# A change to a kernel

A Trainium2 kernel in raw Bass. Each change is traced through the code before it is run; then its result is given, and at the end why.

## The inputs

From the reference program:

~~~python
D_MODEL = 1024
BATCH = 1
SEQ = 1024
DEPTH = 2
DEC_BATCH = 8
DEC_SEQ = 8
PAST_LEN = 8192
PAGE_SIZE = 128
N_AB_LAYERS = (DEPTH + 1) // 2
N_CD_LAYERS = DEPTH // 2
D_A = D_MODEL // 2
CONV_A = 3
N_HEADS_B = 8
NOPE_DIM = 64
ROPE_DIM = 32
V_DIM = 64
Q_RANK = 384
KV_RANK = 256
ROPE_THETA = 10000.0
Q_BLOCK = 128
D_C = D_MODEL // 2
CONV_C = 31
D_D = D_MODEL // 2
G_D = 8
CHUNK = 128
D_FF = ((8 * D_MODEL // 3 + 255) // 256) * 256
D_IN_AB = 3 * D_A + Q_RANK + KV_RANK + ROPE_DIM
D_MIX_AB = D_A + N_HEADS_B * V_DIM
D_IN_CD = 2 * D_C + 2 * D_D
D_MIX_CD = D_C + D_D
EPS = 1e-6
NEG_INF = -1e30
SCALE_B = (NOPE_DIM + ROPE_DIM) ** -0.5
kernel_name = 'hybrid_shortconv_mla_conformer_gmlp_step'
~~~

The reference program's inputs, by name, type and shape:

~~~text
x_prompt: float32 [1, 1024, 1024]
x_sample: float32 [8, 8, 1024]
cache_ckv: float32 [1, 640, 128, 256]
cache_kpe: float32 [1, 640, 128, 32]
state_conv_a: float32 [1, 8, 2, 512]
state_conv_c: float32 [1, 8, 30, 512]
page_table: int32 [8, 64]
c_prompt: float32 [1, 1024]
c_sample: float32 [8, 1024]
w_mod: float32 [2, 1024, 6144]
b_mod: float32 [2, 6144]
norm_mix_pre: float32 [2, 1024]
norm_mix_post: float32 [2, 1024]
norm_ffn_pre: float32 [2, 1024]
norm_ffn_post: float32 [2, 1024]
w_in_ab: float32 [1, 1024, 2208]
conv_a_w: float32 [1, 3, 512]
q_norm: float32 [1, 384]
w_q_up: float32 [1, 384, 768]
kv_norm: float32 [1, 256]
w_kv_up: float32 [1, 256, 1024]
w_out_ab: float32 [1, 1024, 1024]
w_in_cd: float32 [1, 1024, 2048]
conv_c_w: float32 [1, 31, 512]
conv_c_b: float32 [1, 512]
ln_c_g: float32 [1, 512]
ln_c_b: float32 [1, 512]
ln_v_g: float32 [1, 512]
ln_v_b: float32 [1, 512]
w_spatial: float32 [1, 8, 128, 128]
b_spatial: float32 [1, 8, 128]
w_out_cd: float32 [1, 1024, 1024]
w_ffn_gate: float32 [2, 1024, 2816]
w_ffn_up: float32 [2, 1024, 2816]
w_ffn_down: float32 [2, 2816, 1024]
~~~

## The kernel

This version passes the check below. Parts that the changes do not touch are left out, as marked.

~~~python
from contextlib import ExitStack
import numpy as np
import concourse.bass as bass
from concourse import mybir
ALU = mybir.AluOpType
ACT = mybir.ActivationFunctionType
AX = mybir.AxisListType
F32 = mybir.dt.float32
F32R = mybir.dt.float32r
I32 = mybir.dt.int32
ds = bass.ds
P = 128
D = 1024
KD = D // P
NPR = 1024
NB, NT = 8, 8
NSA = NB * NT
T = NPR + NSA
# ... lines 19 to 21 left out
NH, NOPE, ROPE, VD = 8, 64, 32, 64
QR, KR = 384, 256
# ... lines 24 to 36 left out
G4 = 4
NPAIR = NB // 2
HALF_PAGE = PAGE // 2
NG = HALF_PAGE // G4
NQK = 4
# ... lines 42 to 50 left out
    def __init__(self, eng, sem, base=0):
        self.eng, self.sem, self.base, self.n = eng, sem, base, 0
# ... lines 53 to 117 left out
def sems(nc, cm, *names):
    made = [nc.alloc_semaphore(f"{n}_{nc.next_id()}") for n in names]
    cm.owned += made
    return made
def tile(nc, cm, name, shape, dt=F32, side="left"):
    return cm.enter_context(nc.sbuf_tensor(f"{name}_{nc.next_id()}", shape, dt, side=side))
# ... lines 124 to 127 left out
        ins = pe.matmul(c.ps[32 * q:32 * q + 32, bank, 0:Q], c.ones[:, 0:32], sq[:, q * Q:(q + 1) * Q],
                        start=start, stop=stop, skip_group_check=True)
# ... lines 130 to 132 left out
        ins = pe.matmul(c.ps[:, bank + q, 0:Q], c.first_rows[32 * q:32 * q + 32, :], packed[32 * q:32 * q + 32, :],
                        start=True, stop=True)
    return ins
class Stream:
    def __init__(self, c, cm, K, KM=P):
# ... lines 138 to 141 left out
        self.loaded = sems(nc, cm, "w_loaded0", "w_loaded1")
        self.hi_done = sems(nc, cm, "w_hi0", "w_hi1")
        self.lo_done = sems(nc, cm, "w_lo0", "w_lo1")
        self.computed, self.emptied, self.passed = sems(nc, cm, "computed", "emptied", "passed")
    def set(self, u):
        return self.c.ps[:, 4 * u:4 * u + 4, 0:Q]
    def load(self, sp, u, turn, src, m=P):
        sp.wait_ge(self.lo_done[u], turn + 1)
        apart(sp, self.passed)
        sp.dma_start(self.raw[u][:, :, 0:m], src).then_inc(self.loaded[u], 16)
    def hi(self, act, u, turn, n, m=P):
        act.wait_ge(self.loaded[u], 16 * turn + 16)
        act.wait_ge(self.computed, n + 1)
        act.activation(self.w[u][:, 0, :, 0:m], self.raw[u][:, :, 0:m], ACT.Copy).then_inc(self.hi_done[u], 1)
    def lo(self, pool, u, turn, m=P):
        pool.wait_ge(self.hi_done[u], turn + 1)
# ... lines 158 to 167 left out
    def products(self, pe, u, turn, n, HS, m=P):
        pe.wait_ge(self.lo_done[u], turn + 2)
        pe.wait_ge(self.emptied, n + 1)
        three_pass(pe, self.c.ps, 4 * u, self.w[u], HS, self.K, 0, m).then_inc(self.computed, 1)
def three_pass(pe, ps, bank, w, HS, K, col, m, k0=0, k1=None):
# ... lines 173 to 182 left out
NSLOT, NRAW = 6, 2
# ... lines 184 to 213 left out
def stage_tail(c, HS, l, w_out, spill, nxt, out, ring, split, w_ahead):
# ... lines 215 to 221 left out
    with Stage(nc) as cm:
# ... lines 223 to 228 left out
        slots = [w[u][:, :, :] for u in range(NSLOT)]
# ... lines 230 to 237 left out
        w_in = sems(nc, cm, *[f"w_in{u}" for u in range(NRAW + 1)])
        x_in = sems(nc, cm, "x_in0", "x_in1")
# ... lines 240 to 243 left out
        (w_hi, w_lo, computed, freed_act, freed_dve, y_squared, y_added, y_summed, y_root, y_inv, scaled, x_added, x_squared,
         x_acc, x_summed, x_root, x_inv, h_made, h_hi, h_lo, s_step, x_stored) = sems(
            nc, cm, "w_hi", "w_lo", "computed", "freed_act", "freed_dve", "y_squared", "y_added", "y_summed", "y_root", "y_inv",
            "scaled", "x_added", "x_squared", "x_acc", "x_summed", "x_root", "x_inv", "h_made", "h_hi", "h_lo", "s_step", "x_stored")
        sig_done, gated, hid_hi, hid_lo, y_set, f_squared, f_taken, turned, o_copied = sems(
            nc, cm, "sig_done", "gated", "hid_hi", "hid_lo", "y_set", "f_squared", "f_taken", "turned", "o_copied")
        o_out = sems(nc, cm, *[f"o_out{u}" for u in range(4)])
        in_hi, in_lo = sems(nc, cm, "in_hi", "in_lo")
        a_in = sems(nc, cm, "ahead_in0", "ahead_in1")
        a_hi, a_lo, ahead_done, n_lo = sems(nc, cm, "ahead_hi", "ahead_lo", "ahead_done", "next_lo")
        ahead_slot, ahead_raw = CD_SLOT[0:2], sg[:, 0:KD * P]
        sp_passed, = sems(nc, cm, "sp_passed")
# ... lines 256 to 271 left out
        def src(t):
# ... lines 273 to 294 left out
        def turn_out(pe, t):
# ... lines 296 to 305 left out
            ins.then_inc(turned, 1)
        def copy_out(eng, t):
            n = P if t < NTO - 1 else NSA
            eng.wait_ge(turned, t + 1)
# ... lines 310 to 319 left out
        def _(sp):
# ... lines 321 to 324 left out
            def early_load(t):
# ... lines 326 to 329 left out
                sp.dma_start(view(u, 0), src(t)).then_inc(w_in[u], 16)
# ... lines 331 to 513 left out
        def _(act):
            def to_hi(t, slot, u, turn, done):
                if done is not None:
                    act.wait_ge(computed, done)
                act.wait_ge(w_in[u], 16 * turn + 16)
                act.activation(slots[slot][:, 0, :], raw[u][:, :], ACT.Copy).then_inc(w_hi, 1)
            def early_hi(t):
                to_hi(t, early_slot(t), early_raw[t], early_turn[t], U.mix(early_slot(t), 3) + 1 if t >= KD else None)
            def empty(d, q):
# ... lines 523 to 537 left out
                else:
                    act.activation(Y[:, d, 3 * Q:NPR], bank(n)[:, 0:QP], ACT.Copy, scale=g)
                    act.activation(Y[:, d, NPR:T], bank(n)[:, QP:Q], ACT.Copy).then_inc(freed_act, 1)
# ... lines 541 to 589 left out
            def samples_high(p):
                act.wait_ge(s_step, 4 * p + 4)
                act.activation(HS[:, 0, :, NPR:T], hs, ACT.Copy).then_inc(h_hi, 1)
# ... lines 593 to 699 left out
            def ahead_high(u):
                act.wait_ge(a_in[u], 16)
                act.activation(slots[ahead_slot[u]][:, 0, :], ahead_raw, ACT.Copy).then_inc(a_hi, 1)
# ... lines 703 to 1116 left out
MW = 512
NPANEL = 2 * 6 * D // MW
NFIRST = 4
# ... lines 1120 to 1123 left out
        ins = pe.matmul(c.ps[CP * kk:CP * kk + CP, bank, :], c.cpad[:, k0 + kk, :], panel[:, kk, :], start=start, stop=stop,
                        skip_group_check=True)
# ... lines 1126 to 1128 left out
def stage_begin(c, X, spill, x_spilled):
    nc = c.nc
    with Stage(nc) as cm:
# ... lines 1132 to 1139 left out
        XT = NPR // P
# ... lines 1141 to 1148 left out
        c_in, par_in, ones_set, sig, act_in, c_turned, c_set, page_set, par_turned, par_set, rows_set = sems(
            nc, cm, "c_in", "par_in", "ones_set", "sig", "silu_c", "c_turned", "c_set", "page_set", "par_turned", "par_set",
            "rows_set")
        x_in = sems(nc, cm, "x_in0", "x_in1", "x_in2", "x_in3", "xs_in")
        w_in = sems(nc, cm, "w_in0", "w_in1")
        p_in = sems(nc, cm, *[f"panel_in{u}" for u in range(NFIRST)])
        (x_turned, x_set, squared, rooted, inverse, spread_set, spread_made, w_hi, w_lo, p_made, p_copied, p_turned, p_summed,
         p_set) = sems(
# ... lines 1157 to 1161 left out
        for r0, src in ((R_MIXPRE, c.norm_mix_pre), (R_MIXPOST, c.norm_mix_post),
                        (R_FFNPRE, c.norm_ffn_pre), (R_FFNPOST, c.norm_ffn_post),
                        (R_QN, c.q_norm), (R_KVN, c.kv_norm), (R_CB, c.conv_c_b),
                        (R_LG, c.ln_c_g), (R_LB, c.ln_c_b), (R_VG, c.ln_v_g), (R_VB, c.ln_v_b)):
# ... lines 1166 to 1175 left out
        def _(sp):
# ... lines 1177 to 1179 left out
            for t, r0, src in par:
                sp.dma_start(nat[r0:r0 + src.shape[0], t, :], src).then_inc(par_in, 16)
# ... lines 1182 to 1186 left out
            for u in range(2):
                sp.dma_start(panel[u], w_cols(c.w_mod[0], u * MW, MW)).then_inc(p_in[u], 16)
# ... lines 1189 to 1193 left out
            sp.dma_start(panel[2], w_cols(c.w_mod[0], 2 * MW, MW)).then_inc(p_in[2], 16)
            sp.wait_ge(squared, XT + 1)
            sp.dma_start(panel[3], w_cols(c.w_mod[0], 3 * MW, MW)).then_inc(p_in[3], 16)
# ... lines 1197 to 1208 left out
        def _(act):
            for v in range(4):
                src = c.x_prompt[0, v * 2 * P:(v + 1) * 2 * P, :].rearrange("(t p) d -> p t d", p=P)
                act.dma_start(x_nat[:, 2 * v:2 * v + 2, :], src).then_inc(x_in[v], 16)
# ... lines 1213 to 1215 left out
            for t in range(XT + 1):
# ... lines 1217 to 1220 left out
                src = x_nat[:, t, :] if t < XT else xs_nat[:, :]
# ... lines 1222 to 1243 left out
        def _(pe):
            pe.wait_ge(c_in, 48)
            for t in range(XT + 1):
# ... lines 1247 to 1250 left out
                for k in range(KD):
                    src = x_nat[:, t, k * P:(k + 1) * P] if t < XT else xs_nat[:, k * P:(k + 1) * P]
# ... lines 1253 to 1273 left out
            def panel_sum(i):
                pe.wait_ge(p_in[i], 16)
# ... lines 1276 to 1355 left out
def stage_front(c, HS, ya, cq, ckv, kq, tab, ctok, spill, x_spilled):
# ... lines 1357 to 1377 left out
    with Stage(nc) as cm:
# ... lines 1379 to 1392 left out
        w_in = sems(nc, cm, "w_in0", "w_in1")
        pan_in = sems(nc, cm, "panel_in0", "panel_in1")
        t_out = sems(nc, cm, "tokens_out0", "tokens_out1")
        (w_hi, w_lo, h_made, h_hi, h_lo, s_step, computed, freed_act, freed_dve, squared, added, summed, rooted, inverse,
         normed, kpe_set, swapped, sin_set, rope_step, tok_turned, tok_copied, x_out, tables) = sems(
# ... lines 1398 to 1401 left out
        (p_half, p_copied, p_turned, p_summed, p_set, conv_step, last_set, last_turned, last_out, stored) = sems(
# ... lines 1403 to 1417 left out
        def _(sp):
# ... lines 1419 to 1423 left out
            def load_panel(h):
# ... lines 1425 to 1428 left out
                src = c.w_mod[l].rearrange("(k p) n -> p k n", p=P)[:, 4 * (h % 2):4 * (h % 2) + 4, col:col + MW]
                sp.dma_start(pan[h % 2][:, :, :], src).then_inc(pan_in[h % 2], 16)
# ... lines 1431 to 1461 left out
        def _(pe):
# ... lines 1463 to 1492 left out
            def turn_tokens(t):
# ... lines 1494 to 1501 left out
                pe.transpose(c.ps[0:n, 5, 2 * P:2 * P + ROPE], kq[64:96, t * P:t * P + n],
# ... lines 1503 to 1535 left out
        def _(act):
# ... lines 1537 to 1550 left out
            def empty(n):
# ... lines 1552 to 1554 left out
                if kind in ("cq", "ckv"):
                    width = QR if kind == "cq" else KR
# ... lines 1557 to 1568 left out
                elif kind == "kpe":
# ... lines 1570 to 1586 left out
            def copy_tokens(t):
# ... lines 1588 to 1592 left out
                act.activation(dst, c.ps[0:n, 5, 0:KR], ACT.Copy).then_inc(tok_copied, 1)
                act.activation(kt[t % 2][0:n, :], c.ps[0:n, 5, KR:KR + ROPE], ACT.Copy).then_inc(tok_copied, 1)
# ... lines 1595 to 1599 left out
            for n in range(N + 2):
# ... lines 1601 to 1606 left out
                if n < N:
# ... lines 1608 to 1611 left out
                    if n == 11:
                        act.wait_ge(s_step, 3)
                        act.activation(HS[:, 0, :, NPR:T], hs, ACT.Copy).then_inc(h_hi, 1)
# ... lines 1615 to 1651 left out
        def _(dve):
# ... lines 1653 to 1672 left out
            def make_samples():
                step = Link(dve, s_step)
                step(dve.tensor_tensor(hs, X[:, :, NPR:T], rs[:, NPR:T].unsqueeze(1).broadcast_to([P, KD, NSA]), ALU.mult))
# ... lines 1676 to 1679 left out
                dve.tensor_tensor(HS[:, 1, :, NPR:T], hs, HS[:, 0, :, NPR:T].bitcast(F32), ALU.subtract).then_inc(h_lo, 1)
# ... lines 1681 to 1684 left out
            def norm(src, k, row, j):
                dve.wait_ge(inverse, 4 * j + 4)
                dve.scalar_tensor_tensor(out=src[:, k, :], in0=src[:, k, :], scalar=c.par[:, 1, row + k:row + k + 1],
# ... lines 1688 to 1773 left out
            dve.wait_ge(last_turned, 1)
            dve.tensor_copy(last_t[:, :], c.ps[0:18, 5, 0:DA]).then_inc(last_out, 1)
class FirstPages:
# ... lines 1777 to 1796 stand in the diff
        self.kT = self.keys[:, n:m].rearrange("p (s e j r) -> p s e j r", s=3, e=2, j=G4)
        self.later_rows = self.keys[:, m:m + (KR // 32 + 1) * 2 * NH * NT].rearrange("p (n e r) -> p n e r", e=2, r=NH * NT)
    def gather_pages(self, pool, c, out, g, e, done):
        i, j = g // NG, g % NG
        blocks = c.cache_ckv[0].rearrange("n (h k) r -> (n h) (k r)", h=2 * NG)
        pool.indirect_dma_start(out.rearrange("p a r -> p (a r)"), None, blocks,
                                bass.IndirectOffsetOnAxis(c.ckv_rows[:, 2 * i + e, j:j + 1], 0)).then_inc(done, 16)
    def gather_kpe(self, pool, c, out, v, e, done):
        i, q = v // NQK, v % NQK
        blocks = c.cache_kpe[0].rearrange("n (h k) r -> (n h) (k r)", h=2 * NQK)
        pool.indirect_dma_start(out.rearrange("p a d -> p (a d)"), None, blocks,
                                bass.IndirectOffsetOnAxis(c.kpe_rows[:, 2 * i + e, q:q + 1], 0)).then_inc(done, 16)
# ... lines 1809 to 1815 stand in the diff
                      qlat[32 * j:32 * j + 32, :, e, :, :].rearrange("p k b h t -> p k b (h t)")).then_inc(done, 16)
def stage_attention(c, cq, ckv, kq, tab, yb, qlat, qpe, first):
    nc = c.nc
    NQ = NPR // P
# ... lines 1820 to 1826 stand in the diff
        st = [tile(nc, cm, f"softmax{u}", [P, 4]) for u in range(4)]
        q_sin = [work[:, u * T:(u + 1) * T] for u in range(2)]
        wq = work[:, 3 * NPR:3 * NPR + 3 * NH * P].rearrange("p (k h n) -> p k h n", k=3, h=NH)
        pr = [work[:, u * NPR:(u + 1) * NPR] for u in range(3)]
        pt = [work[:, (3 + u) * NPR:(4 + u) * NPR] for u in range(4)]
        wukT = [(tab, kq)[h // 4][0:NOPE, h % 4 * KR:(h % 4 + 1) * KR] for h in range(NH)]
        (kv_in, wq_in, swap_set, w_turned, w_copied, v_made, v_act, v_dve, k_made, k_act, k_dve, pe_set, q_made, q_act,
         q_sin_set, q_cos_set, q_roped, lat_made, lat_copied, qpe_set) = sems(
            nc, cm, "kv_in", "wq_in", "swap_set", "w_turned", "w_copied", "v_made", "v_act", "v_dve", "k_made", "k_act",
            "k_dve", "pe_set", "q_made", "q_act", "q_sin_set", "q_cos_set", "q_roped", "lat_made", "lat_copied", "qpe_set")
        (scored, masked, peaked, biased, exped, inverted, normed, turned, t_copied, valued, v_copied) = sems(
            nc, cm, "scored", "masked", "peaked", "biased", "exped", "inverted", "normed", "turned", "t_copied", "valued",
# ... lines 1839 to 1846 stand in the diff
        def head(u):
            return 2 * (u // (2 * NQ)) + u % 2
        def blk(u):
# ... lines 1850 to 1854 left out
        for u in range(NU):
            first_piece.append(first_piece[-1] + len(pieces(u)))
        @block.sync
        def _(sp):
            sp.dma_start(wkv_all, c.w_kv_up[0].rearrange("(k p) n -> p k n", p=P)).then_inc(kv_in, 16)
# ... lines 1860 to 1865 left out
            for a in range(4):
                load_rows(sp, first.q_rows, qlat, slice(0, 2), a, first.q_in)
            sp.wait_ge(qpe_set, 4)
            sp.dma_start(first.q_rows[:, KR // 32, :, :], qpe[:, 0:2, :, :].rearrange("p b h t -> p b (h t)")
                         ).then_inc(first.q_in, 16)
        @block.tensor
        def _(pe):
            pe.wait_ge(kv_in, 16)
            for h in range(NH):
                for k in range(2):
                    ins = pe.transpose(c.ps[0:NOPE, 4 + h // 2, (h % 2) * KR + k * P:(h % 2) * KR + (k + 1) * P],
# ... lines 1877 to 1886 left out
            for i in range(NH // 2):
# ... lines 1888 to 1897 left out
            for h in range(NH):
# ... lines 1899 to 1909 left out
            def scores(u):
                h, b = head(u), blk(u)
                if u < 2:
                    pe.wait_ge(q_act, NH - 1)
                    pe.wait_ge(q_cos_set, NH - 1)
                else:
                    pe.wait_ge(exped, u - 1)
# ... lines 1917 to 1919 left out
                for lo, hi in pieces(u):
                    ins = pe.matmul(sc[u % 2][:, lo:hi], qa[0:QH, h, b * P:(b + 1) * P], ka[0:QH, h, lo:hi],
                                    start=True, stop=True)
                ins.then_inc(scored, 1)
            def latents():
                pe.wait_ge(q_act, NH)
                pe.wait_ge(q_cos_set, NH)
                for k in range(2):
                    for h in range(NH):
                        ins = pe.matmul(c.ps[:, 4 + k, h * NSA:(h + 1) * NSA], wukT[h][:, k * P:(k + 1) * P],
                                        qa[0:NOPE, h, NPR:T], start=True, stop=True)
                ins.then_inc(lat_made, 1)
            def turn(u):
                pe.wait_ge(normed, u + 1)
                for j, (lo, hi) in enumerate(pieces(u)):
                    p = first_piece[u] + j
                    if p < 2:
                        pe.wait_ge(lat_copied, 2)
                    else:
                        pe.wait_ge(t_copied, p - 1)
                    for a in range(lo, hi, P):
                        ins = pe.transpose(c.ps[:, 4 + p % 2, a - lo:a - lo + P], pr[u % 3][:, a:a + P], c.ident)
# ... lines 1942 to 1948 stand in the diff
                            pe.matmul(own[64 * e:64 * e + 64, i * NSA:(i + 1) * NSA],
                                      qlat[:, k, 2 * i + e, :, :].rearrange("p h t -> p (h t)"), ckv[:, k, NPR:T],
                                      start=(k == 0), stop=False, skip_group_check=True)
                for i in range(NPAIR):
                    for e in range(2):
                        ins = pe.matmul(own[64 * e:64 * e + 64, i * NSA:(i + 1) * NSA],
                                        qpe[64:96, 2 * i + e, :, :].rearrange("p h t -> p (h t)"), kq[64:96, NPR:T],
                                        start=False, stop=True, skip_group_check=True)
                ins.then_inc(own_scored, 1)
            def values(m):
                b = blk(2 * m)
# ... lines 1960 to 1967 stand in the diff
                        h = head(u)
                        ins = pe.matmul(c.ps[64 * e:64 * e + 64, 6 + m % 2, 0:P], va[:, k, h * VD:(h + 1) * VD],
                                        pt[u % 4][:, k * P:(k + 1) * P], start=(k == 0), stop=(k == b))
                ins.then_inc(valued, 1)
            scores(0)
            scores(1)
            latents()
# ... lines 1975 to 1981 stand in the diff
                if u >= 2 and (u - 2) % 2:
                    values((u - 2) // 2)
        @block.scalar
        def _(act):
# ... lines 1986 to 1988 left out
            for i in range(NH // 2):
# ... lines 1990 to 1992 left out
            for h in range(NH):
                act.wait_ge(q_made, h + 1)
                act.activation(quads(qa[0:NOPE, h, :]), c.ps[0:NOPE, 4 * (h % 2):4 * (h % 2) + 4, 0:Q], ACT.Copy
                               ).then_inc(q_act, 1)
            def exp(u):
                n = (blk(u) + 1) * P
                act.wait_ge(biased, u + 1)
                if u == 0:
                    act.wait_ge(q_roped, NH)
                if u >= 3:
                    act.wait_ge(turned, first_piece[u - 2])
                act.activation(pr[u % 3][:, 0:n], sc[u % 2][:, 0:n], ACT.Exp, bias=st[u % 4][:, 1:2], scale=SCALE,
                               accum_out=st[u % 4][:, 2:3]).then_inc(exped, 1)
            def copy_turned(u):
                if u >= 4:
                    act.wait_ge(valued, (u - 4) // 2 + 1)
                for j, (lo, hi) in enumerate(pieces(u)):
                    p = first_piece[u] + j
                    act.wait_ge(turned, p + 1)
                    act.activation(pt[u % 4][:, lo:hi], c.ps[:, 4 + p % 2, 0:hi - lo], ACT.Copy).then_inc(t_copied, 1)
            def copy_values(m):
                i, b = head(2 * m) // 2, blk(2 * m)
                act.wait_ge(valued, m + 1)
                act.activation(yb[:, i, b * P:(b + 1) * P], c.ps[:, 6 + m % 2, 0:P], ACT.Copy).then_inc(v_copied, 1)
            for u in range(NU + 3):
                if u < NU:
# ... lines 2019 to 2032 stand in the diff
            r = ROPE // 2
            for j in range(2):
                dve.tensor_copy(wq[:, :, :, QH + j * r:QH + (j + 1) * r],
# ... lines 2036 to 2043 left out
            for i in range(NH // 2):
# ... lines 2045 to 2047 left out
            for h in range(NH):
# ... lines 2049 to 2054 left out
                dve.tensor_tensor(quads(qa[64:96, h, :]), q[64:96], quads(tab[64:96, :]), ALU.mult).then_inc(q_cos_set, 1)
            def maxes(u):
# ... lines 2057 to 2059 left out
                dve.wait_ge(scored, u + 1)
# ... lines 2061 to 2068 left out
            def invert(u):
                s = st[u % 4]
                dve.wait_ge(exped, u + 1)
# ... lines 2072 to 2075 left out
            for k in range(2):
                dve.tensor_copy(qlat[:, k, :, :, :], c.ps[:, 4 + k, :].rearrange("p (h b t) -> p b h t", h=NH, b=NB)
                                ).then_inc(lat_copied, 1)
            for u in range(NU):
                invert(u)
                if u + 2 < NU:
                    maxes(u + 2)
            step = Link(dve, own_step)
            dve.wait_ge(own_scored, 1)
            step(dve.tensor_tensor(own, own, c.decmask, ALU.add))
            step(dve.tensor_reduce(first.own_m[:, :], own.rearrange("p (i n) -> p i n", i=NPAIR), AX.X, ALU.max))
            step(dve.tensor_scalar(first.own_b[:, :], first.own_m[:, :], -SCALE, None, ALU.mult))
# ... lines 2088 to 2099 stand in the diff
            for h in range(NH):
                pool.tensor_copy(ka[64:96, h, :], kq[64:96, 0:NPR]).then_inc(pe_set, 1)
            pool.wait_ge(pe_set, NH)
            for e in range(2):
                first.gather_kpe(pool, c, first.kpe[:, e, :, :], 0, e, first.kpe_in)
            for e in range(2):
                first.gather_pages(pool, c, first.pages[e], 0, e, first.first_in)
            pool.wait_ge(first.kpe_in, 32)
            pool.wait_ge(first.first_in, 32)
            for h in range(NH):
                pool.wait_ge(q_sin_set, h + 1)
                pool.wait_ge(q_cos_set, h + 1)
                pool.tensor_tensor(qa[64:96, h, :], qa[64:96, h, :], q_sin[h % 2][64:96, :], ALU.add).then_inc(q_roped, 1)
            pool.wait_ge(q_roped, NH)
            for r in range(4):
                pool.tensor_copy(qpe[32 * r:32 * r + 32, :, :, :],
                                 qa[64:96, :, NPR:T].rearrange("p h (b t) -> p b h t", b=NB)).then_inc(qpe_set, 1)
# ... lines 2117 to 2128 stand in the diff
    G = NPAIR * NG
    H = G // 2
    NH_ = NG // 2
    W = 2 * G4 * P
# ... lines 2133 to 2140 stand in the diff
        own_p = pr[:, 0:NPAIR * NSA].rearrange("p (i n) -> p i n", i=NPAIR)
        own_pt = pt[0:NSA, 0:NPAIR * P].rearrange("p (i n) -> p i n", i=NPAIR)
        acc = tile(nc, cm, "acc_all", [P, NPAIR, KR])
        ls, own_m = first.sums, first.own_m
        wkv = cT[:, 0, :, :, :].rearrange("p e j r -> p (e j r)").rearrange("p (k n) -> p k n", k=2)
        olat = pt.rearrange("p (k h b t) -> p k h b t", k=2, h=NH, b=NB)
        mx = [tile(nc, cm, f"run{u}", [P, 5]) for u in range(2)]
# ... lines 2148 to 2154 stand in the diff
        cm.owned += first.sems
        wkv_in, = sems(nc, cm, "wkv_in")
        (own_turned, own_copied, own_valued, own_ready,
         scored, maxed, biased, exped, pt_turned, pt_set, valued, summed, summed_l,
         inverted, o_ready, o_turned, o_copied, y_made, y_copied) = sems(
            nc, cm, "own_turned", "own_copied",
            "own_valued", "own_ready", "scored", "maxed", "biased", "exped",
# ... lines 2162 to 2164 left out
        S_ = c.ps[:, 0:4, 0:KR]
        PT_ = c.ps[:, 4:6, :]
        O_ = [c.ps[:, 6 + u, 0:KR] for u in range(2)]
        ownT = c.ps[0:NSA, 4, :]
        ownO = [c.ps[:, 6 + n // 2, n % 2 * KR:(n % 2 + 1) * KR] for n in range(NPAIR)]
        def page(g, e):
            return first.pages[e] if g == 0 else slots[(g - 1) % NPB][:, e, :, :]
        @block.sync
        def _(sp):
            def rows(i):
                u, e = i % 2, slice(2 * i, 2 * i + 2)
                if i >= 2:
                    sp.wait_ge(scored, NH_ * (i - 1))
                for a in range(4):
                    load_rows(sp, q9[u], qlat, e, a, q_in[u])
                sp.dma_start(q9[u][:, NCH, :, :], qpe[:, e, :, :].rearrange("p b h t -> p b (h t)")).then_inc(q_in[u], 16)
# ... lines 2181 to 2184 left out
            rows(2)
            rows(3)
            sp.wait_ge(scored, H)
# ... lines 2188 to 2194 stand in the diff
                    pool.tensor_tensor(ring[1][:, t, 1, :], ring[0][t][:, :], ring[1][:, t, 0, :].bitcast(F32), ALU.subtract
                                       ).then_inc(w_lo, 1)
                if g % (NG // NQK) == 0:
                    v = g // (NG // NQK)
# ... lines 2199 to 2205 stand in the diff
                    first.gather_pages(pool, c, page(g, e), g, e, p_in[(g - 1) % NPB])
        @block.tensor
        def _(pe):
            def scores(h):
# ... lines 2210 to 2212 left out
                pe.wait_ge(q_in[i % 2], 272 * (i // 2) + 272)
                pe.wait_ge(turned, 2 * h + 2)
                pe.wait_ge(kturned, 2 * h + 2)
                if h >= 1:
                    pe.wait_ge(exped, h)
                for n in range(NCH + 1):
                    for a in range(4):
                        rows = slice(32 * a, 32 * a + 32)
                        for e in range(2):
                            keys = cT[rows, pair, e, :, 32 * n:32 * n + 32] if n < NCH else kT[rows, pair, e, :, :]
                            ins = pe.matmul(S_[64 * e:64 * e + 64, a, :].rearrange("p (s j i) -> p s j i", s=2, j=G4),
                                            q9[i % 2][rows, n, e, :], keys, start=(n == 0), stop=(n == NCH))
                ins.then_inc(scored, 1)
            def turn_p(h):
                u = h % 2
                pe.wait_ge(exped, h + 1)
# ... lines 2229 to 2232 left out
                for j in range(2 * G4):
                    ins = pe.transpose(PT_[:, j // G4, j % G4 * P:(j % G4 + 1) * P], pr[:, j * P:(j + 1) * P], c.ident)
                ins.then_inc(pt_turned, 1)
            def values(h):
# ... lines 2237 to 2242 left out
                for j in range(2 * G4):
                    g = 2 * h + j // G4
                    m = P * (j if 2 * h % 3 < (2 * h + 1) % 3 else (j + G4) % (2 * G4))
                    for e in range(2):
                        ins = pe.matmul(O_[u][64 * e:64 * e + 64, :], pt[:, m + 64 * e:m + 64 * e + 64],
                                        page(g, e)[:, j % G4, :], start=(j == 0), stop=(j == 2 * G4 - 1))
                    if j % G4 == G4 - 1:
                        ins.then_inc(valued, 1)
            scores(0)
            for i in range(NPAIR):
# ... lines 2253 to 2255 left out
            for i in range(NPAIR):
# ... lines 2257 to 2265 left out
            for k in range(2):
                for i in range(NPAIR):
# ... lines 2268 to 2271 left out
            for h in range(NH):
# ... lines 2273 to 2279 left out
        def _(act):
# ... lines 2281 to 2285 left out
            def exps(h):
# ... lines 2287 to 2292 left out
                act.activation(pr.rearrange("p (j a i) -> p a j i", j=2 * G4, a=4),
                               S_.rearrange("p a (j i) -> p a j i", j=2 * G4), ACT.Exp, bias=mx[u][:, 1:2], scale=SCALE,
                               accum_out=mx[u][:, 3:4]).then_inc(exped, 1)
# ... lines 2296 to 2305 left out
        def _(dve):
            def turn(g):
                v = g // (NG // NQK)
                if g >= 3:
                    dve.wait_ge(scored, (g - 3) // 2 + 1)
                dve.wait_ge(p_in[(g - 1) % NPB], 32 * ((g - 1) // NPB) + 32)
                for e in range(2):
                    ins = first.turn_pages(dve, g, e, page(g, e))
                ins.then_inc(turned, 1)
                dve.wait_ge(k_in[v % 2], 32 * (v // 2) + 32)
                for e in range(2):
                    ins = first.turn_kpe(dve, g, e, pk[v % 2])
                ins.then_inc(kturned, 1)
            def maxes(h):
                u = h % 2
                prev = own_m[:, h // NH_:h // NH_ + 1] if h % NH_ == 0 else mx[1 - u][:, 0:1]
                dve.wait_ge(scored, h + 1)
# ... lines 2323 to 2327 left out
            def sums(h):
# ... lines 2329 to 2332 left out
                dve.scalar_tensor_tensor(out=ls[:, i:i + 1], in0=ls[:, i:i + 1], scalar=mx[u][:, 2:3], in1=mx[u][:, 3:4],
                                         op0=ALU.mult, op1=ALU.add).then_inc(summed_l, 1)
                if h >= 1:
# ... lines 2336 to 2345 stand in the diff
                    dve.wait_ge(own_valued, 1)
                    for i in range(NPAIR):
                        ins = dve.tensor_copy(acc[:, i, :], ownO[i])
                    ins.then_inc(own_ready, 1)
                else:
                    sums(h - 1)
                if 2 * h + 4 < G:
                    turn(2 * h + 4)
# ... lines 2354 to 2358 left out
            dve.tensor_tensor(acc[:, :, :], acc[:, :, :], ls[:, :].unsqueeze(2).broadcast_to([P, NPAIR, KR]),
                              ALU.mult).then_inc(o_ready, 1)
            dve.wait_ge(o_turned, 1)
            for k in range(2):
                ins = dve.tensor_copy(olat[:, k, :, :, :],
                                      c.ps[:, 5 + k, :].rearrange("p (b h t) -> p h b t", b=NB, h=NH))
            ins.then_inc(o_copied, 1)
            dve.wait_ge(y_made, 1)
            for e in range(2):
                dve.tensor_copy(yb[64 * e:64 * e + 64, :, NPR:T],
# ... lines 2369 to 2372 left out
CD_ORDER = (2, 3, 0, 1)
CD_TILES = [(kind, j) for j in range(KA) for kind in ("g", "a")] + [("v", s) for s in CD_SLOT] + [("u", s) for s in CD_SLOT]
CD_COLUMN = {"a": 0, "g": DA, "u": 2 * DA, "v": 3 * DA}
NTL = NPR // P + 1
TOKENS = [NTL - 1] + list(range(NTL - 1))
# ... lines 2378 to 2381 left out
CD_AT = {u: n for n, u in enumerate(CD_UNITS)}
TAPS_P = (10, 11, 12, 13)
TAPS_V = tuple(CONVC - n for n in TAPS_P)
def stage_cd(c, HS, ring, w_next):
# ... lines 2386 to 2390 left out
    NV, NU = CD_AT["v", TOKENS[0], 0], CD_AT["u", 0, CD_ORDER[0]]
# ... lines 2392 to 2395 left out
    HALF = NPR // 2
# ... lines 2397 to 2417 left out
    def last_u(i):
        return NU + KA * i + KA - 1
    def steps_by(n):
# ... lines 2421 to 2427 left out
        if n < NU:
            return min(steps_mid, steps_of[3] + TAPS_V[3] * (k - 3) // 3)
        return min(steps_of[4], steps_mid + 3 * (n - NU + 1))
# ... lines 2431 to 2449 left out
    with Stage(nc) as cm:
# ... lines 2451 to 2454 left out
        zl = tile(nc, cm, "glu_3", [P, T])
        pacc = [tile(nc, cm, f"conv_part{u}", [P, T]) for u in range(2)]
        prod = [tile(nc, cm, f"tap_product{u}", [P, T]) for u in range(2)]
# ... lines 2458 to 2470 left out
        w_in = sems(nc, cm, "w_in0", "w_in1")
        (w_hi, w_lo, computed, freed_act, freed_dve, conv_step, prod_made, pool_added, y_set, zs_set, last_set, windowed,
         s_reduced, sp_in, w_turned, w_masked, rep_made, rep_set, bias_set) = sems(
# ... lines 2474 to 2476 left out
        (v_stats, v_aggr, v_root, v_inv, v_norm, vs_step, stored, v_stored, last_turned, last_out, y_stored, cleared) = sems(
            nc, cm, "v_stats", "v_aggr", "v_root", "v_inv", "v_norm", "vs_step", "stored", "v_stored", "last_turned",
            "last_out", "y_stored", "cleared")
        (ln_added, ln_meant, centred, squared, ln_folded, ln_var, ln_root, ln_inv, ln_scaled, sig_done, shifted, yc_set, c_hi,
         c_lo, d_hi, d_lo) = sems(
# ... lines 2482 to 2497 left out
        MEAN = {NS + 2: 0, NS + 6: 1, NU + 6: 2, NU + 7: 3}
        VAR = {NU + 4: (0, 1), NU + 10: (2,), NU + 12: (3,)}
        CENTRE = {NS + 2: 0, NS + 6: 1, NU + 7: 2, NU + 8: 3}
        SCALE = {NU + 6: 0, NU + 7: 1, NU + 12: 2, NU + 13: 3}
        GATED = {NU + 9: 0, NU + 11: 1, NU + 14: 2}
        LOW_D = {NU + 8: 0, NU + 11: 1, NU + 15: 2}
# ... lines 2504 to 2506 left out
        sigmoids = [vn[:, :, :].rearrange("p t d -> p (t d)")[:, q * T:(q + 1) * T] for q in range(4)]
# ... lines 2508 to 2510 left out
        def _(sp):
            def load(t):
                if t >= 2:
                    sp.wait_ge(w_lo, t - 1)
                if t < len(CD_TILES):
                    kind, j = CD_TILES[t]
                    src = w_cols(w_d, CD_COLUMN[kind] + j * P)
                else:
                    src = w_cols(w_next, (t - len(CD_TILES)) * P)
                sp.dma_start(raw[t % 2][:, :].rearrange("p (k n) -> p k n", k=KD), src).then_inc(w_in[t % 2], 16)
# ... lines 2521 to 2673 left out
        def _(act):
# ... lines 2675 to 2693 left out
            def history(j):
# ... lines 2695 to 2699 left out
                act.activation(last[:, j, :], z[j][:, NPR - H0:T], ACT.Copy).then_inc(last_set, 1)
# ... lines 2701 to 2741 left out
            def silu(i):
                q = CD_ORDER[i]
                act.wait_ge(ln_scaled, i + 1)
                act.wait_ge(computed, NU)
# ... lines 2746 to 2898 left out
        def _(dve):
            def step(m):
# ... lines 2901 to 2913 left out
                src = z[j][:, h * HALF + o0 - d:(h + 1) * HALF - d]
# ... lines 2915 to 2973 left out
            def spatial(n):
# ... lines 2975 to 2982 left out
                for k in range(KA):
# ... lines 2984 to 2987 left out
                    else:
                        src = bank(n)[:, k * NSA:(k + 1) * NSA].rearrange("p (b t) -> p b t", b=NB)
# ... lines 2990 to 2998 left out
            def take_u(n):
                _, s, q = CD_UNITS[n]
                dve.wait_ge(computed, n + 1)
                dve.wait_ge(freed_dve, freed_count[NU - 1])
# ... lines 3003 to 3081 left out
def build(nc, a, o):
# ... lines 3083 to 3085 left out
    with ExitStack() as cm:
        c.ps = cm.enter_context(nc.psum_tensor("ps", [P, 8, 512], F32))
# ... lines 3088 to 3110 left out
        with ExitStack() as sc:
# ... lines 3112 to 3114 left out
            with ExitStack() as fr:
# ... lines 3116 to 3119 left out
                x_spilled = nc.alloc_semaphore("x_spilled")
# ... lines 3121 to 3137 left out
def shape_constants():
# ... lines 3139 to 3145 left out
    for b in range(NB):
        own = (j[None, :] // NT == b) & (j[None, :] % NT <= t[:, None])
# ... lines 3148 to 3182 left out
~~~

## The check

Each version is built for the chip and then run in the instruction-level simulator with its race detector on. The run must end, and the outputs must be finite and agree with the reference within bounds. A version can fail by a data race, a semaphore race, a deadlock, NaN or inf, wrong values, a read of memory that it has not written, or a refusal by the build. The simulator fills memory that was never written with NaN and refuses most reads of bytes that still belong to an earlier tile.

## Change 1, to the kernel above

~~~diff
--- before.py
+++ after.py
@@ -1777,20 +1777,25 @@
     def __init__(self, c, cm):
         nc = c.nc
         self.pages = [c.raw_front[e][:, :].rearrange("p (j r) -> p j r", j=G4) for e in range(2)]
-        self.second = tile(nc, cm, "pages_ckv0", [P, 2, G4, KR])
+        second = tile(nc, cm, "pages_ckv0", [P, 2, G4, KR])
+        self.queries = tile(nc, cm, "q_all", [P, NH * T])
+        n = 2 * G4 * KR
+        self.slots = [second] + [self.queries[:, u * n:(u + 1) * n].rearrange("p (e j r) -> p e j r", e=2, j=G4) for u in range(4)]
         self.kpe = tile(nc, cm, "pages_kpe0", [P, 2, NG // NQK, G4 * ROPE])
+        m = NG // NQK * G4 * ROPE
+        self.later_kpe = self.queries[:, 4 * n:4 * n + m].rearrange("p (a d) -> p a d", a=NG // NQK)
         self.q_rows = tile(nc, cm, "q_rows0", [P, KR // 32 + 1, 2, NH * NT])
         self.keys = tile(nc, cm, "k_all", [P, NH * NPR])
         self.own_m = tile(nc, cm, "own_max", [P, NPAIR])
         self.own_b = tile(nc, cm, "own_bias", [P, NPAIR])
         self.sums = tile(nc, cm, "sum_all", [P, NPAIR])
         self.first_in = nc.alloc_semaphore("first_pages_in")
-        self.second_in = nc.alloc_semaphore("second_pages_in")
+        self.slots_in = [nc.alloc_semaphore(f"pages_in{u}") for u in range(3)]
         self.kpe_in = nc.alloc_semaphore("first_kpe_in")
         self.q_in = nc.alloc_semaphore("first_q_in")
         self.turned = nc.alloc_semaphore("pages_turned")
         self.kturned = nc.alloc_semaphore("kpe_turned")
-        self.sems = [self.first_in, self.second_in, self.kpe_in, self.q_in, self.turned, self.kturned]
+        self.sems = [self.first_in, *self.slots_in, self.kpe_in, self.q_in, self.turned, self.kturned]
         n = 3 * 2 * G4 * KR
         self.cT = self.keys[:, 0:n].rearrange("p (s e j r) -> p s e j r", s=3, e=2, j=G4)
         m = n + 3 * 2 * G4 * ROPE
@@ -1809,7 +1814,7 @@
     def turn_pages(self, dve, g, e, src):
         return dve.transpose(self.cT[:, g % 3, e, :, :].rearrange("p j r -> p (j r)"), src.rearrange("p j r -> p (j r)"))
     def turn_kpe(self, dve, g, e, src):
-        return dve.transpose(self.kT[:, g % 3, e, :, :].rearrange("p j r -> p (j r)"), src[:, e, g % (NG // NQK), :])
+        return dve.transpose(self.kT[:, g % 3, e, :, :].rearrange("p j r -> p (j r)"), src[e][:, g % (NG // NQK), :])
 def load_rows(eng, q, qlat, e, a, done):
     for j in range(4):
         eng.dma_start(q[32 * a:32 * a + 32, j:KR // 32:4, :, :],
@@ -1820,7 +1825,7 @@
     NU = NH * NQ
     NP2 = NU // 2
     with Stage(nc) as cm:
-        qa = tile(nc, cm, "q_all", [P, NH, T])
+        qa = first.queries[:, :].rearrange("p (h n) -> p h n", h=NH)
         ka = first.keys[:, :].rearrange("p (h n) -> p h n", h=NH)
         va = tile(nc, cm, "v_all", [P, NQ, NH * VD])
         work = tile(nc, cm, "work", [P, 7 * NPR])
@@ -1839,8 +1844,8 @@
             "v_copied")
         block = cm.enter_context(nc.Block())
         sc = [c.ps[:, 2 * u:2 * u + 2, :].rearrange("p a n -> p (a n)") for u in range(2)]
-        wkv_all = first.second[:, :, :, :].rearrange("p k j r -> p k (j r)")
-        own = c.ps[:, 7, 0:NPAIR * NSA]
+        wkv_all = first.slots[0][:, :, :, :].rearrange("p k j r -> p k (j r)")
+        own = c.ps[:, 0, 0:NPAIR * NSA]
         own_p = ckv[:, 0, 0:NPAIR * NSA].rearrange("p (i n) -> p i n", i=NPAIR)
         own_scored, own_step, own_exped = sems(nc, cm, "own_scored", "own_step", "own_exped")
         heads = wkv_all.rearrange("p k (h n) -> p k h n", n=P)
@@ -1942,7 +1947,7 @@
                     ins.then_inc(turned, 1)
             def own_scores():
                 pe.wait_ge(qpe_set, 4)
-                pe.wait_ge(v_copied, NP2 - 2)
+                pe.wait_ge(exped, NU - 1)
                 for k in range(2):
                     for i in range(NPAIR):
                         for e in range(2):
@@ -1960,8 +1965,6 @@
                 pe.wait_ge(t_copied, first_piece[2 * m + 2])
                 if m >= 2:
                     pe.wait_ge(v_copied, m - 1)
-                if m == NP2 - 1:
-                    pe.wait_ge(own_exped, NPAIR)
                 for k in range(b + 1):
                     for e in range(2):
                         u = 2 * m + e
@@ -1975,7 +1978,7 @@
             for u in range(NU + 2):
                 if u + 2 < NU:
                     scores(u + 2)
-                if u == NU:
+                if u == NU - 1:
                     own_scores()
                 if 1 <= u <= NU:
                     turn(u - 1)
@@ -2019,14 +2022,14 @@
                     exp(u)
                 if 2 <= u < NU + 2:
                     copy_turned(u - 2)
-                if u >= 4 and u % 2 == 0:
-                    copy_values((u - 4) // 2)
                 if u == NU:
                     act.wait_ge(own_step, 3)
                     for i in range(NPAIR):
                         act.activation(own_p[:, i, :], own[:, i * NSA:(i + 1) * NSA], ACT.Exp,
                                        bias=first.own_b[:, i:i + 1], scale=SCALE, accum_out=first.sums[:, i:i + 1]
                                        ).then_inc(own_exped, 1)
+                if u >= 4 and u % 2 == 0:
+                    copy_values((u - 4) // 2)
         @block.vector
         def _(dve):
             dve.wait_ge(wq_in, 48)
@@ -2088,12 +2091,12 @@
             dve.wait_ge(scored, NU)
             dve.wait_ge(first.kpe_in, 32)
             for g in range(2):
-                dve.wait_ge(first.second_in if g else first.first_in, 32)
+                dve.wait_ge(first.slots_in[g - 1] if g else first.first_in, 32)
                 for e in range(2):
-                    ins = first.turn_pages(dve, g, e, first.second[:, e, :, :] if g else first.pages[e])
+                    ins = first.turn_pages(dve, g, e, first.slots[g - 1][:, e, :, :] if g else first.pages[e])
                 ins.then_inc(first.turned, 1)
                 for e in range(2):
-                    ins = first.turn_kpe(dve, g, e, first.kpe)
+                    ins = first.turn_kpe(dve, g, e, [first.kpe[:, 0, :, :], first.kpe[:, 1, :, :]])
                 ins.then_inc(first.kturned, 1)
         @block.gpsimd
         def _(pool):
@@ -2117,12 +2120,16 @@
                 pool.wait_ge(qpe_set, r + 1)
             pool.wait_ge(k_made, NH // 2)
             for e in range(2):
-                first.gather_pages(pool, c, first.second[:, e, :, :], 1, e, first.second_in)
+                first.gather_pages(pool, c, first.slots[0][:, e, :, :], 1, e, first.slots_in[0])
             for u in range(NU):
                 n = (blk(u) + 1) * P
                 pool.wait_ge(inverted, u + 1)
                 pool.tensor_scalar(pr[u % 3][:, 0:n], pr[u % 3][:, 0:n], st[u % 4][:, 3:4], None, ALU.mult
                                    ).then_inc(normed, 1)
+            pool.wait_ge(scored, NU)
+            for g in (2, 3):
+                for e in range(2):
+                    first.gather_pages(pool, c, first.slots[g - 1][:, e, :, :], g, e, first.slots_in[g - 1])
 def stage_paged(c, ckv, ctok, qlat, qpe, yb, ring, w_next, first):
     nc = c.nc
     R = NH * NT
@@ -2133,8 +2140,9 @@
     NCH = KR // 32
     with Stage(nc) as cm:
         NPB = 7
-        slots = [first.second] + [tile(nc, cm, f"pages_ckv{u}", [P, 2, G4, KR]) for u in range(1, NPB)]
-        pk = [first.kpe, tile(nc, cm, "pages_kpe1", [P, 2, NG // NQK, G4 * ROPE])]
+        slots = first.slots + [tile(nc, cm, f"pages_ckv{u}", [P, 2, G4, KR]) for u in range(len(first.slots), NPB)]
+        pk = [[first.kpe[:, 0, :, :], first.kpe[:, 1, :, :]],
+              [first.later_kpe, tile(nc, cm, "pages_kpe1", [P, NG // NQK, G4 * ROPE])[:, :, :]]]
         cT, kT = first.cT, first.kT
         q9 = [first.q_rows, first.later_rows]
         pr, pt = ckv[:, 0, 0:W], ckv[:, 1, 0:W]
@@ -2148,7 +2156,7 @@
         AHEAD = (3, 4)
         w_in = sems(nc, cm, "w_in0", "w_in1")
         w_hi, w_lo = sems(nc, cm, "w_hi", "w_lo")
-        p_in = [first.second_in] + sems(nc, cm, *[f"ckv_in{u}" for u in range(1, NPB)])
+        p_in = first.slots_in + sems(nc, cm, *[f"ckv_in{u}" for u in range(3, NPB)])
         k_in = [first.kpe_in] + sems(nc, cm, "kpe_in1")
         q_in = [first.q_in] + sems(nc, cm, "q_in1")
         turned, kturned = first.turned, first.kturned
@@ -2188,7 +2196,7 @@
             sp.dma_start(wkv, c.w_kv_up[0].rearrange("(k p) n -> p k n", p=P)).then_inc(wkv_in, 16)
         @block.gpsimd
         def _(pool):
-            for g in range(2, G):
+            for g in range(4, G):
                 if g % 2 == 0 and (g - NPB - 3) // 2 in AHEAD:
                     t = AHEAD.index((g - NPB - 3) // 2)
                     pool.wait_ge(w_hi, t + 1)
@@ -2199,7 +2207,7 @@
                     if v >= 2:
                         pool.wait_ge(kturned, (v - 1) * (NG // NQK))
                     for e in range(2):
-                        first.gather_kpe(pool, c, pk[v % 2][:, e, :, :], v, e, k_in[v % 2])
+                        first.gather_kpe(pool, c, pk[v % 2][e], v, e, k_in[v % 2])
                 if g > NPB:
                     pool.wait_ge(valued, g - NPB + 1)
                 for e in range(2):
@@ -2336,10 +2344,9 @@
                     dve.wait_ge(summed, h)
                 dve.scalar_tensor_tensor(out=acc[:, i, :], in0=acc[:, i, :], scalar=mx[u][:, 2:3], in1=O_[u],
                                          op0=ALU.mult, op1=ALU.add).then_inc(summed, 1)
+            turn(2)
             for h in range(H):
                 maxes(h)
-                if h == 0:
-                    turn(2)
                 if 2 * h + 3 < G:
                     turn(2 * h + 3)
                 if h == 0:
~~~

### Trace

1. Hunks in order.
   - `FirstPages.__init__`: local `second`, new tile `queries` [P, NH*T], list `slots` of five, `later_kpe`, three semaphores `slots_in` in place of `second_in`.
   - `turn_kpe`: indexes `src[e]`.
   - `qa` becomes a view of `queries`.
   - `wkv_all` reads `slots[0]`; `own` moves from PSUM bank 7 to bank 0.
   - `own_scores` waits `exped` instead of `v_copied`.
   - `values` loses its `own_exped` wait.
   - `own_scores` is called at u == NU - 1.
   - ACT runs the own exps before `copy_values`.
   - DVE's first turns use the new names.
   - Pool gathers pages 2 and 3 at the end of attention.
   - `stage_paged`: `slots`, `pk`, `p_in`, gather loop from 4, `pk[v % 2][e]`, and `turn(2)` hoisted above the loop.

2. Sizes. NH*T = 8*1088 = 8704 floats. n = 2*4*256 = 2048, so the four views end at 8192. m = 4*4*32 = 512, and `later_kpe` ends at 8704, exactly the tile's end. Later `n` and `m` are reassigned before `cT`, `kT` and `later_rows` use them: `n = 3 * 2 * G4 * KR`, `m = n + ...`. No view is out of bounds.

3. Space. In attention, 34816 B per partition leaves as `q_all` and returns in `first`. In `stage_paged`, `queries` adds 34816 B; four tiles of 8192 B go, and `pages_kpe1` shrinks from 4096 to 2048 B. That is 32768 + 2048 = 34816, net zero. The line that constructs `FirstPages` is left out; its printed uses are these two stages. Space closes on the printed lines.

4. Shapes. `qa` is a three-dimensional view indexed just as before. `gather_kpe` rearranges "p a d", and each of `first.kpe[:, e, :, :]`, `later_kpe` and the new tile is [P, 4, 128]. `src[e][:, g % 4, :]` is [P, 128], with a list passed at both call sites. `slots` has 5 + 2 = 7 entries and `p_in` 3 + 4 = 7, matching NPB. These are legal operands.

5. Can pages 2 and 3 overwrite queries still in use? `slots[1]` and `slots[2]` cover columns 0 to 4095, heads 0 to 3. The gathers follow `pool.wait_ge(scored, NU)`, NU = 64. `scored` rides on the last matmul of each score unit, and `latents()` comes after only `scores(0)` and `scores(1)`. The Trainium skill's TensorE page says matmuls complete in program order, so count 64 covers every PE read of `qa`. ACT's and DVE's writes were seen by PE through `q_act` and `q_cos_set` at NH. Pool's additions are held by `pool.wait_ge(q_roped, NH)`, and its `qpe` copies by `pool.wait_ge(qpe_set, r + 1)`. SP reads `qpe` and `qlat`, not `qa`. Closed.

6. These gathers are issued at the end of attention. Destination and semaphores belong to `first`, and the index and source do not belong to the stage. The reader `turn(2)` waits `p_in[1]` at 32*(1//7)+32 = 32, the full sum of two gathers of 16; `turn(3)` waits `p_in[2]` likewise. So no partial count is trusted. The next increments of `p_in[1]` come at g = 9, after `valued` >= 9-7+1 = 3, which follows page 2's turn and value matmuls. No semaphore race.

7. The remaining first gathers: g = 4 goes to `slots[3]`, g = 5 to `slots[4]`, both in `queries` and unread by then; g = 6 and 7 use new tiles. At g = 4, v = 1 fills `pk[1]` through `k_in[1]`. Starting at 4 skips no kpe gather, since 2 and 3 are not multiples of 4. At g = 8, v = 2 rewrites `pk[0]` after `kturned` >= 4, that is pages 0 to 3 turned. The AHEAD values fall at g = 16 and 18, still within the loop. At g = 63, slot 62 % 7 = 6, and `valued` >= 57 covers page 56, the slot's prior page.

8. Bank 0: is it free when own scores begin? `sc[0]` holds banks 0 and 1, `sc[1]` banks 2 and 3. Unit 62 uses `sc[0]`, unit 63 `sc[1]`; `scores(63)` is issued at u = 61. At u = 63 PE waits `exped` >= 63, so `exp(62)` has finished reading bank 0, and it itself waited `biased` >= 63, after the DVE work on it. `exp(63)` may run alongside, but in banks 2 and 3. Turns use banks 4 and 5, values 6 and 7. No collision.

9. Does the bank change affect accumulation? Both latent passes and the rope pass keep order and flags. The first write to every own column is the k = 0 matmul with `start=True`, so neither old score data nor old written-bits of bank 0 enter. The sequence's result is the same function of its operands in either bank. `qlat` is ready because `turn(0)` waited `lat_copied` 2 earlier on PE; `qpe_set` is waited directly.

10. Is the removed `own_exped` wait still needed? It kept `values(31)` out of bank 7 while own scores were there. Own scores now sit in bank 0, which no matmul in attention writes after them. The exps write `own_p` in `ckv` columns 0 to 255, while the own matmuls read columns 1024 and up. Nothing printed in attention needs that wait.

11. Deadlock at the tail, by hand. PE u = 63: own scores (needs `exp(62)`, ACT u = 62), `turn(62)`, `values(30)`. PE u = 64: `turn(63)`. PE u = 65: `values(31)`. ACT u = 63: `exp(63)`, `copy_turned(61)`. ACT u = 64: `copy_turned(62)`, then `own_step` 3. DVE finishes `invert(63)` after `exped` 64, then waits `own_scored`, already issued by PE ahead of `turn(62)`. `turn(62)` needs `normed` 63, which Pool gives after `inverted` 63. Nothing there waits on ACT's u = 64 tail.

12. Delayed `copy_values(30)` follows the exps. `values(30)` needs `v_copied` 29, from ACT u = 60; `values(31)` needs 30, from ACT u = 62. `copy_turned(63)` and `copy_values(31)` come at u = 65 and 66. The old order had `copy_values` first, but no waiter of `own_step` depends on it. The chain ends.

13. Hoisted `turn(2)`. With g = 2 < 3 it waits only DMA counts, `p_in[1]` 32 and `k_in[0]` 32, the latter full since attention. It writes `cT` and `kT` slot 2. `scores(0)` reads pages 0 and 1, slots 0 and 1, so reads and writes are disjoint. `turned` goes from 2 to 3, and `scores(0)` needs 2. `turn(3)`, rewriting slot 0, stays after `maxes(0)` and waits `scored` 1; `scores(1)` needs 4. Neither cycle nor overlap arises.

14. Attention's turns of pages 0 and 1 wait `first_in` and `slots_in[0]` at 32, matching the page 1 gather. That gather still follows `k_made` before replacing `wkv_all` in `slots[0]`.

15. No fault remains. The riskiest access is the gather of pages 2 and 3 over `queries`, closed by `pool.wait_ge(scored, NU)` with Pool's own waits. Next is bank 0, closed by `pe.wait_ge(exped, NU - 1)`. The residual doubt is in left-out uses of the renamed attributes and the allocation scope. The forecast is a pass.

Verdict before the run: it passes the check (chance of passing: 88 in 100).

### Result

The version passed the check. It also gave the right result on a Trainium2 chip.

## Why change 1 passed

A near version was refused by the build:

~~~text
AssertionError: ran out of SBUF while allocating tensor acc_all_6681 (dt.float32[128, 4, 256]); need 4096B, have 2240B (base=194336, top=196576)
  line 3177, in program: build(nc, a, o)
  line 3136, in build: stage_paged(c, ckv, ctok, qlat, qpe, yb, ring, c.w_out_ab[0], first)
  line 2148, in stage_paged: acc = tile(nc, cm, "acc_all", [P, NPAIR, KR])
  line 123, in tile: return cm.enter_context(nc.sbuf_tensor(f"{name}_{nc.next_id()}", shape, dt, side=side))
~~~

From that version to this one:

~~~diff
--- before.py
+++ after.py
@@ -1783,4 +1783,6 @@
         self.slots = [second] + [self.queries[:, u * n:(u + 1) * n].rearrange("p (e j r) -> p e j r", e=2, j=G4) for u in range(4)]
         self.kpe = tile(nc, cm, "pages_kpe0", [P, 2, NG // NQK, G4 * ROPE])
+        m = NG // NQK * G4 * ROPE
+        self.later_kpe = self.queries[:, 4 * n:4 * n + m].rearrange("p (a d) -> p a d", a=NG // NQK)
         self.q_rows = tile(nc, cm, "q_rows0", [P, KR // 32 + 1, 2, NH * NT])
         self.keys = tile(nc, cm, "k_all", [P, NH * NPR])
@@ -1813,5 +1815,5 @@
         return dve.transpose(self.cT[:, g % 3, e, :, :].rearrange("p j r -> p (j r)"), src.rearrange("p j r -> p (j r)"))
     def turn_kpe(self, dve, g, e, src):
-        return dve.transpose(self.kT[:, g % 3, e, :, :].rearrange("p j r -> p (j r)"), src[:, e, g % (NG // NQK), :])
+        return dve.transpose(self.kT[:, g % 3, e, :, :].rearrange("p j r -> p (j r)"), src[e][:, g % (NG // NQK), :])
 def load_rows(eng, q, qlat, e, a, done):
     for j in range(4):
@@ -2095,5 +2097,5 @@
                 ins.then_inc(first.turned, 1)
                 for e in range(2):
-                    ins = first.turn_kpe(dve, g, e, first.kpe)
+                    ins = first.turn_kpe(dve, g, e, [first.kpe[:, 0, :, :], first.kpe[:, 1, :, :]])
                 ins.then_inc(first.kturned, 1)
         @block.gpsimd
@@ -2140,5 +2142,6 @@
         NPB = 7
         slots = first.slots + [tile(nc, cm, f"pages_ckv{u}", [P, 2, G4, KR]) for u in range(len(first.slots), NPB)]
-        pk = [first.kpe, tile(nc, cm, "pages_kpe1", [P, 2, NG // NQK, G4 * ROPE])]
+        pk = [[first.kpe[:, 0, :, :], first.kpe[:, 1, :, :]],
+              [first.later_kpe, tile(nc, cm, "pages_kpe1", [P, NG // NQK, G4 * ROPE])[:, :, :]]]
         cT, kT = first.cT, first.kT
         q9 = [first.q_rows, first.later_rows]
@@ -2205,5 +2208,5 @@
                         pool.wait_ge(kturned, (v - 1) * (NG // NQK))
                     for e in range(2):
-                        first.gather_kpe(pool, c, pk[v % 2][:, e, :, :], v, e, k_in[v % 2])
+                        first.gather_kpe(pool, c, pk[v % 2][e], v, e, k_in[v % 2])
                 if g > NPB:
                     pool.wait_ge(valued, g - NPB + 1)
~~~

The tightest point is SBUF space in `stage_paged`. `queries` now stays allocated there at 8704 × 4 = 34816 B per partition, while only four page tiles of 8192 B, 32768 B in all, disappear. That alone adds 2048 B.

The near version stopped there. Its `pk` still held `tile(nc, cm, "pages_kpe1", [P, 2, NG // NQK, G4 * ROPE])`, 4096 B. The message says `acc` needs 4096 B and has 2240 B, so it is 1856 B short. The message decides this by the builder's allocation limit.

This version puts one half of that buffer in the tail of `queries`: `self.queries[:, 4 * n:4 * n + m]`, columns 8192 to 8703, unused by the four page views. The remaining tile `[P, NG // NQK, G4 * ROPE]` is 2048 B. The 2048 B saved cover the shortfall and leave 192 B after `acc`.

Reusing that tail is ordered too. It belongs to head 7 of `qa`, and `later_kpe` is first written at g = 4 in `stage_paged`. Pool has by then executed `pool.wait_ge(scored, NU)`, after PE's last score read, and `pool.wait_ge(qpe_set, r + 1)` for the sample columns. The latents' reads precede `scores(2)` on PE, whose matmuls complete in program order by the skill page.

The trace in hindsight. Step 11's last sentence is too wide: it holds for what `own_step` needs, but `values(31)` waits through `t_copied` for `copy_turned(63)`, which ACT runs behind its u = 64 tail. No cycle follows, since that tail does not wait for `values(31)`. Step 3 decided it: 34816 B added against 32768 + 2048 B removed; the near run confirms that the last 2048 B were needed. Steps 5 and 13 order the early gathers and turns.

The space doubt in step 15, resting on the left-out construction of `first`, is settled by the successful build.

Step 9 does not test one thing: with k outermost, each `start=(k == 0)`, read as the skill page's `first_mm`, clears the bank's bits over its quadrants, so for i = 0 to 2 the k = 1 matmul would overwrite k = 0. These flags stand unchanged in the earlier kernel. The check compares within bounds, so the pass does not show whether such an error is hidden there.

To carry over. When a stage's tile is kept alive into the next stage so that its bytes can hold prefetched buffers, sum in bytes what stays and what goes, and use the tile's tail only after its last reader is ordered.
